# A change to a kernel

A Trainium2 kernel in raw Bass. Each change is traced through the code before it is run; then its result is given, and at the end why.

## The inputs

From the reference program:

~~~python
D_MODEL = 1024
BATCH = 1
SEQ = 256
DEPTH = 1
BLOCK = 128
A_GROUPS = 4
A_GROUP_DIM = 128
A_WIDTH = A_GROUPS * A_GROUP_DIM
B_HEADS = 4
B_QK_DIM = 64
B_V_DIM = 2 * B_QK_DIM
B_QK_WIDTH = B_HEADS * 2 * B_QK_DIM
B_WIDTH = B_HEADS * B_V_DIM
C_HEADS = 8
C_HEAD_DIM = 64
C_WIDTH = C_HEADS * C_HEAD_DIM
N_BRANCHES = 3
GATE_WIDTH = N_BRANCHES * D_MODEL
IN_SPLITS = (A_WIDTH, A_WIDTH, B_QK_WIDTH, B_QK_WIDTH, B_WIDTH, C_WIDTH, C_WIDTH, C_WIDTH, GATE_WIDTH)
IN_WIDTH = 2 * A_WIDTH + 2 * B_QK_WIDTH + B_WIDTH + 3 * C_WIDTH + GATE_WIDTH
N_EXPERTS = 16
N_GROUPS = 4
EXPERTS_PER_GROUP = N_EXPERTS // N_GROUPS
TOP_K = 2
D_FF_EXPERT = 512
EPS = 1e-6
kernel_name = "hybrid_gated_gmlp_diffattn_stickbreak_groupmoe"
_drawn_inputs = setup_inputs
def setup_inputs(seed: int = 0) -> dict:
    key = jax.random.key(seed)
    ks = jax.random.split(key, 20)
    f32 = jnp.float32
    resid = (2 * DEPTH) ** -0.5
    nrm = lambda k, shape, s: jax.random.normal(k, shape, dtype=f32) * s
    return {
        "x": nrm(ks[0], (BATCH, SEQ, D_MODEL), 1.0),
        "norm_mix_gain": 1.0 + nrm(ks[1], (DEPTH, D_MODEL), 0.02),
        "w_in": nrm(ks[2], (DEPTH, D_MODEL, IN_WIDTH), D_MODEL ** -0.5),
        "gmlp_w_s": nrm(ks[3], (DEPTH, A_GROUPS, BLOCK, BLOCK), BLOCK ** -0.5),
        "gmlp_b_s": 1.0 + nrm(ks[4], (DEPTH, A_GROUPS, BLOCK), 0.02),
        "gmlp_v_gain": 1.0 + nrm(ks[5], (DEPTH, A_WIDTH), 0.02),
        "diff_lambda": nrm(ks[6], (DEPTH, 4, B_QK_DIM), 0.1),
        "diff_subln_gain": 1.0 + nrm(ks[7], (DEPTH, B_V_DIM), 0.02),
        "w_up_a": nrm(ks[8], (DEPTH, A_WIDTH, D_MODEL), A_WIDTH ** -0.5),
        "w_up_b": nrm(ks[9], (DEPTH, B_WIDTH, D_MODEL), B_WIDTH ** -0.5),
        "w_up_c": nrm(ks[10], (DEPTH, C_WIDTH, D_MODEL), C_WIDTH ** -0.5),
        "w_out": nrm(ks[11], (DEPTH, D_MODEL, D_MODEL), D_MODEL ** -0.5 * resid),
        "norm_ffn_gain": 1.0 + nrm(ks[12], (DEPTH, D_MODEL), 0.02),
        "router_w": nrm(ks[13], (D_MODEL, N_EXPERTS), D_MODEL ** -0.5),
        "router_bias": nrm(ks[14], (N_EXPERTS,), 0.01),
        "moe_w1": nrm(ks[15], (DEPTH, N_EXPERTS, D_MODEL, D_FF_EXPERT), D_MODEL ** -0.5),
        "moe_w3": nrm(ks[16], (DEPTH, N_EXPERTS, D_MODEL, D_FF_EXPERT), D_MODEL ** -0.5),
        "moe_w2": nrm(ks[17], (DEPTH, N_EXPERTS, D_FF_EXPERT, D_MODEL), D_FF_EXPERT ** -0.5 * resid),
        "final_gain": 1.0 + nrm(ks[18], (D_MODEL,), 0.02),
    }
def setup_inputs(seed=0):
    import zlib
    import numpy as np
    out = dict(_drawn_inputs(seed))
    spreads = {}
    factors = {'norm_mix_gain': 2.781,
     'gmlp_b_s': 19.294,
     'gmlp_v_gain': 27.903,
     'final_gain': 24.51,
     'diff_lambda': 5.671,
     'diff_subln_gain': 64.0,
     'norm_ffn_gain': 8.0,
     'router_bias': 4.012}
    for name, (base, spread) in spreads.items():
        noise = np.random.default_rng([zlib.crc32(name.encode()), seed]).standard_normal(out[name].shape)
        drawn = base * np.exp(spread * noise) if base else spread * noise
        out[name] = __import__('jax').numpy.asarray(drawn.astype(out[name].dtype))
    for name, factor in factors.items():
        out[name] = (out[name] * factor).astype(out[name].dtype)
    return out
~~~

## The kernel

This version passes the check below. Parts that the changes do not touch are left out, as marked.

~~~python
from contextlib import ExitStack
import concourse.bass as bass
import concourse.mybir as mybir
F32 = mybir.dt.float32
F32R = mybir.dt.float32r
I32 = mybir.dt.int32
ALU = mybir.AluOpType
ACT = mybir.ActivationFunctionType
AX = mybir.AxisListType
P = 128
EPS = 1e-6
LAMBDA_INIT = 0.8 - 0.6
MASKED = -1e30
def trunk(nc, x, norm_mix_gain, w_in, gmlp_w_s, gmlp_b_s, gmlp_v_gain, diff_lambda, diff_subln_gain,
          w_up_a, w_up_b, w_up_c, w_out, norm_ffn_gain, router_w, router_bias,
          moe_w1, moe_w3, moe_w2, final_gain, out):
    T, D = x.shape[1], x.shape[2]
    TT, KD = T // P, D // P
    NG = gmlp_w_s.shape[1]
    AW = NG * P
    BH, BQ = 4, 64
    CH, CD = 8, 64
    E = router_w.shape[1]
# ... lines 24 to 27 left out
    PAIRS = E // 2
    J = 64
# ... lines 30 to 33 left out
    RING, MIX_RING = 8, 4
    W1_SLOTS, W3_SLOTS, W2_SLOTS = ((4, 5), (1, 2)), (0, 3), (6, 7)
    CW = 512
    UA, VA, QB, KB, VB, QC, KC, VC = range(8)
    PROJ = [QB, KB, VB, QC, KC, VC, VA, UA]
# ... lines 39 to 41 left out
    chunks = [w_in_v[:, :, c * CW:(c + 1) * CW] for c in PROJ]
    gate_chunk, up_chunk = {}, {}
    for name, c0, up in BRANCHES:
        gate_chunk[name] = (len(chunks), len(chunks) + 2)
        up_chunk[name] = len(chunks) + 1
        chunks += [w_in_v[:, :, c0 * CW:(c0 + 1) * CW], up[0].rearrange("(k p) n -> p k n", p=P),
                   w_in_v[:, :, (c0 + 1) * CW:(c0 + 2) * CW]]
# ... lines 49 to 70 stand in the diff
    TIMELINE += [("c_sums", 6), ("c_sums", 7), ("c_logits", 6), ("c_logits", 7), ("a_gelu", 0), ("gate", (0, 0)),
                 ("c_values", 6), ("c_values", 7), ("gate", (0, 1)), ("gate", (0, 2)), ("a_mix", 0)]
    TIMELINE += [("gate", (0, d)) for d in range(3, KD)]
    TIMELINE += [("gate", (b, d)) for b in (1, 2) for d in range(KD)]
    with ExitStack() as ctx:
        def sb(name, shape, dt=F32):
            return ctx.enter_context(nc.sbuf_tensor(name, shape, dt))
# ... lines 78 to 84 stand in the diff
        ring = at("ring", [P, RING, 4096], 0, F32)
        shared = MIX_RING * SLOT
        w_hi = [at(f"w_hi{b}", [P, KD, HALF], shared + b * SLOT // 2) for b in range(2)]
        w_lo = [at(f"w_lo{b}", [P, KD, HALF], shared + SLOT + b * SLOT // 2) for b in range(2)]
        x_hi = at("x_hi", [P, KD, T], shared + 2 * SLOT)
        x_lo = at("x_lo", [P, KD, T], shared + 2 * SLOT + SLOT // 2)
        b_bias = at("b_bias", [P, BH, W3], shared + 3 * SLOT, F32)
        o_b = at("o_b", [P, TT, BH, P], shared + 3 * SLOT + 4 * BH * W3, F32)
        prob = at("prob", [P, 4, W3], shared + 3 * SLOT + 4 * (BH * W3 + TT * BH * P), F32)
# ... lines 94 to 100 stand in the diff
        qcT = work[:, 3072:4096].rearrange("p (h t) -> p h t", t=T)
        kcT = work[:, 4096:5120].rearrange("p (h t) -> p h t", t=T)
        vc = work[:, 5120:6144].rearrange("p (a n) -> p a n", a=TT)
# ... lines 104 to 110 stand in the diff
        ye = work[:, 2048:3072]
        heT = work[:, 3072:3584].rearrange("p (f j) -> p f j", j=2 * J)
# ... lines 113 to 119 stand in the diff
        lam_in = sb("lam_in", [P, 4, BQ])
        b_row = sb("b_row", [1, NG * P])
        rw = sb("rw", [P, KD, E])
        ffn_gain = sb("ffn_gain", [P, KD])
        rbias = sb("rbias", [P, E])
        wsT = sb("wsT", [P, NG, P])
        ident = sb("ident", [P, P])
        ones = sb("ones", [P, P])
        from_here = sb("from_here", [P, P])
        before = sb("before", [P, P])
# ... lines 130 to 136 left out
        ws = o_b[:, 0, :, :]
# ... lines 138 to 142 left out
        PAIR, ODD, NTH, UP_TO = range(4)
        plan_f = sb("plan_f", [P, 4, PASSES + 1])
        plan = sb("plan", [1, 4, PASSES + 1], I32)
        sums = sb("sums", [P, 3, 2 * PAIRS])
# ... lines 147 to 154 stand in the diff
        ws_masked = sem("ws_masked")
        bias_scaled, bias_masked = sem("bias_scaled"), sem("bias_masked")
        act_stat, dve_stat = sem("act_stat"), sem("dve_stat")
        xn_ready = sem("xn_ready")
        turned = sem("turned")
        turn_taken_a, turn_taken_d = sem("turn_taken_a"), sem("turn_taken_d")
        ws_turned, wsT_ready = sem("ws_turned"), sem("wsT_ready")
        w_hi_ready, w_lo_ready = sem("w_hi_ready"), sem("w_lo_ready")
        proj_done = sem("proj_done")
        pj_taken = [sem("pj_taken0"), sem("pj_taken1")]
        b_scored, b_max, b_exp, b_comb, b_diff, b_turned, b_turn_taken = (
            sem(n) for n in ("b_scored", "b_max", "b_exp", "b_comb", "b_diff", "b_turned", "b_turn_taken"))
        b_ov, b_ov_a, b_ov_d, b_normed, b_nturned, b_ready = (
            sem(n) for n in ("b_ov", "b_ov_a", "b_ov_d", "b_normed", "b_nturned", "b_ready"))
        c_scored, c_z, c_ln, c_sp, c_summed, c_lo, c_prob, c_ov, c_ready = (
# ... lines 170 to 177 stand in the diff
            sem(n) for n in ("routed", "aff_exp", "masked", "chosen_ready", "pos_done", "planned"))
        stored = sem("stored")
        events = [sem(n) for n in ("sel", "gated", "gathered", "xg_a", "xg_d", "w1_done", "w3_done", "silu", "he",
                                   "he_turned", "heT", "gt_turned", "gt", "y_done", "ye_a", "ye_d", "scattered")]
        (sel_ready, gated_ready, gathered, xg_a, xg_d, w1_done, w3_done, silu_ready, he_ready,
# ... lines 183 to 198 stand in the diff
        def before_experts(j):
            return len([i for i in range(NC) if i % MIX_RING == j]) if j < MIX_RING else 0
        SS, MS, RS, NRS = 0, 8, 16, 20
        LAMP, LAME, NLAM = 24, 26, 28
        NMAX, SUM, COEF = 32, 40, 48
        SSB, MSB, RSB = 56, 64, 72
# ... lines 205 to 210 stand in the diff
            dst = {UA: uT, VA: va, QB: qbT, KB: kbT, VB: vb, QC: qcT, KC: kcT, VC: vc}[PROJ[c]]
            if PROJ[c] in (VA, VB, VC):
                return dst[:, :, half * HALF:(half + 1) * HALF]
            return dst[:, 2 * half:2 * half + 2, :]
        def bank_view(c, half):
            return bank[:, PJ + half, :].rearrange("p (h t) -> p h t", t=T)
# ... lines 217 to 219 left out
            with eng.Fori(0, passes) as n:
                expert_pass(n)
        def planned_value(eng, row, n, lo, hi):
            return eng.value_load(plan[0:1, row, bass.ds(n, 1)], min_val=lo, max_val=hi)
# ... lines 224 to 230 stand in the diff
                sp.dma_start(ring[:, j, :].rearrange("p (k n) -> p k n", n=matrix.shape[3]),
                             matrix[0, idx].rearrange("(k p) n -> p k n", p=P)).then_inc(slot_full[j], 16)
            for i in range(NC):
                if i == gate_chunk["C"][1]:
                    sp.wait_ge(b_max, BH)
                    sp.wait_ge(c_ov, CH)
                    sp.wait_ge(b_nturned, 2)
                    sp.wait_ge(act_stat, 7)
# ... lines 239 to 258 stand in the diff
            def after_pair(p, odd, w1_too):
                passes = planned_value(sp, UP_TO, p, 1, PASSES)
                sp.wait_ge(w3_done, passes + 1)
                for e in range(2):
                    expert_chunk(W3_SLOTS[e], moe_w3, 2 * p + 2 + e)
                sp.wait_ge(y_done, 2 * passes + 1)
                for e in range(2):
                    expert_chunk(W2_SLOTS[e], moe_w2, 2 * p + 2 + e)
                if w1_too:
                    sp.wait_ge(w1_done, passes + 1)
                    for e in range(2):
                        expert_chunk(W1_SLOTS[odd][e], moe_w1, 2 * p + 4 + e)
            sp.wait_ge(planned, 1)
            with sp.Fori(0, PAIRS // 2 - 1) as pp:
                for odd in range(2):
                    after_pair(pp * 2 + odd, odd, True)
# ... lines 275 to 281 stand in the diff
        def _(pool):
            pool.memset(ident[:, :], 0.0).then_inc(pool_step, 1)
            pool.wait_ge(pool_step, 1)
            pool.affine_select(out=ident[:, :], in_=ident[:, :], compare_op=ALU.not_equal, fill=1.0, base=0,
# ... lines 286 to 293 left out
                               pattern=[[-1, P]], channel_multiplier=1).then_inc(consts_pool, 1)
            pool.affine_select(out=before[:, :], in_=ones[:, :], compare_op=ALU.is_gt, fill=0.0, base=0,
                               pattern=[[1, P]], channel_multiplier=-1).then_inc(consts_pool, 1)
            for c in (0, 2):
# ... lines 298 to 303 stand in the diff
                                   pattern=[[0, NG], [-1, P]], channel_multiplier=1).then_inc(ws_masked, 1)
                pool.wait_ge(bias_scaled, BH)
                pool.affine_select(out=b_bias[:, :, 0:P], in_=b_bias[:, :, 0:P], compare_op=ALU.is_ge, fill=MASKED,
                                   base=0, pattern=[[0, BH], [-1, P]], channel_multiplier=1)\
                    .then_inc(bias_masked, 1)
                pool.affine_select(out=b_bias[:, :, P:W3], in_=b_bias[:, :, P:W3], compare_op=ALU.is_ge, fill=MASKED,
# ... lines 310 to 317 stand in the diff
                pool.tensor_tensor(w_lo[q % 2][:, :, :], w_half(q), w_hi[q % 2][:, :, :].bitcast(F32),
                                   ALU.subtract).then_inc(w_lo_ready, 1)
                if q == 0:
                    masks()
                    pool.wait_ge(xn_ready, TT)
                    pool.dma_start(gain[:, :], norm_ffn_gain[0].partition_broadcast(P)).then_inc(ld_ffn, 16)
            pool.wait_ge(ld_small, 16 * 7)
            pool.tensor_tensor(rw[:, :, :], rw[:, :, :], ffn_gain[:, :].unsqueeze(2).to_broadcast([P, KD, E]),
                               ALU.mult).then_inc(rw_scaled, 1)
            pool.wait_ge(xn2_ready, TT)
            pool.dma_start(gain[:, :], final_gain.partition_broadcast(P)).then_inc(ld_final, 16)
        @block.scalar
        def _(act):
            def square_sum(src, dst, width):
                act.activation(scratch_of(width), src, ACT.Square, accum_out=dst).then_inc(act_stat, 1)
            def scratch_of(width):
                return scratch[:, 0:width]
# ... lines 335 to 356 stand in the diff
            sqrt(col(RS, TT), col(MS, TT), 2)
            for g in range(4):
                act.wait_ge(turned, g + 1)
                act.activation(x_hi[:, 2 * g:2 * g + 2, :], bank[:, SC + g, :].rearrange("p (k t) -> p k t", t=T),
                               ACT.Copy).then_inc(turn_taken_a, 1)
            act.preload_act_table_set("natural_log_exp_and_others")
            def proj(c, half):
                if half or PROJ[c] in (UA, VA):
                    return
                act.wait_ge(proj_done, 2 * c + 1)
                act.activation(proj_dst(c, half), bank_view(c, half), ACT.Copy).then_inc(pj_taken[0], 1)
            def b_scores(h):
                q = h % 2
                act.wait_ge(b_max, h + 1)
                for m in range(2):
                    for blk, (lo, hi) in enumerate(((0, P), (P, W3))):
                        act.activation(prob[:, 2 * q + m, lo:hi], prob[:, 2 * q + m, lo:hi], ACT.Exp,
                                       bias=col(NMAX + 4 * q + 2 * blk + m),
                                       accum_out=col(SUM + 4 * q + 2 * blk + m)).then_inc(b_exp, 1)
                if h == 0:
                    act.wait_ge(dve_stat, 4)
                    act.activation(col(LAME, 2), col(LAMP, 2), ACT.Exp).then_inc(act_stat, 1)
            def b_turn(h):
# ... lines 380 to 382 left out
                act.activation(diffT[:, h % 2, :], bank[:, TR, 0:W3], ACT.Copy).then_inc(b_turn_taken, 1)
            def b_values(h):
# ... lines 385 to 390 left out
            def b_norm(_):
                sqrt(col(RSB, TT * BH), col(MSB, TT * BH), 6)
            def b_done(_):
# ... lines 394 to 417 left out
            def a_gelu_(_):
                act.wait_ge(pj_taken[0], 8)
                act.wait_ge(pj_taken[1], 8)
# ... lines 421 to 424 left out
                for a in range(TT):
                    if a:
                        act.wait_ge(act_stat, 6)
                    act.activation(mix_scratch, va[:, a, :], ACT.Square,
                                   accum_out=col(SSV + a)).then_inc(act_stat, 1)
                sqrt(col(RSV, TT), col(MSV, TT), 8)
            def gate_(b, d):
                n = KD * b + d
                act.wait_ge(proj_done, 16 + n + 1)
                if n >= 2:
                    act.wait_ge(up_taken, n - 1)
                act.activation(gate[:, n % 2, :], bank[:, PJ + n % 2, 0:T], ACT.Sigmoid)\
                   .then_inc(pj_taken[n % 2], 1)
# ... lines 438 to 443 left out
            def turned_rows(half, a):
                act.wait_ge(turned2, 2 * a + 1)
                act.activation(hT[:, 0:4, a * P:(a + 1) * P], bank[:, SC + 2 * a, :].rearrange("p (k t) -> p k t", t=P),
                               ACT.Copy).then_inc(turn2_a, 1)
# ... lines 448 to 454 stand in the diff
            sqrt(col(RS, TT), col(MS, TT), 10)
            act.preload_act_table_set("natural_log_exp_and_others")
            act.wait_ge(routed, 1)
            act.wait_ge(nrs_ready, 1)
            for a in range(TT):
                act.activation(rt[:, 0, a * E:(a + 1) * E], bank[:, SC, a * E:(a + 1) * E], ACT.Exp,
                               scale=col(NRS + a)).then_inc(aff_exp, 1)
# ... lines 462 to 482 left out
            act.wait_ge(act_stat, 11)
            for a in range(TT):
                if a:
                    act.wait_ge(act_stat, 11 + a)
                act.activation(scratch_of(D).rearrange("p (b n) -> p b n", b=2), bank[:, a:4:2, :], ACT.Square,
                               accum_out=col(SS + a)).then_inc(act_stat, 1)
# ... lines 489 to 491 left out
        def _(dve):
# ... lines 493 to 497 left out
            def mean_inverse(dst, src, width):
                stat(dve.tensor_scalar(dst, src, 1.0 / width, EPS, ALU.mult, ALU.add))
                stat(dve.reciprocal(dst, dst))
# ... lines 501 to 540 stand in the diff
                    dve.wait_ge(bias_masked, 2)
                dve.wait_ge(b_scored, h + 1)
                p2 = prob[:, 2 * q:2 * q + 2, :]
                for m in range(2):
                    dve.scalar_tensor_tensor(out=prob[:, 2 * q + m, :], in0=bank[:, SC + m, 0:W3], scalar=B_SCALE,
                                             in1=b_bias[:, h, :], op0=ALU.mult, op1=ALU.add).then_inc(b_comb, 1)
# ... lines 547 to 553 left out
            def b_combine(h):
                q = h % 2
                if h == 0:
                    dve.wait_ge(ld_small, 16 * 7)
# ... lines 558 to 562 left out
                    dve.wait_ge(act_stat, 4)
                    dve.scalar_tensor_tensor(out=col(NLAM), in0=col(LAME + 1), scalar=-LAMBDA_INIT, in1=col(LAME),
                                             op0=ALU.add, op1=ALU.subtract).then_inc(consts_dve, 1)
# ... lines 566 to 586 left out
            def b_values(h):
# ... lines 588 to 590 left out
            def b_norm(_):
# ... lines 592 to 598 left out
            def b_done(_):
# ... lines 600 to 619 left out
            def a_gelu_(_):
                dve.wait_ge(act_stat, 7)
                mean_inverse(col(MSV, TT), col(SSV, TT), AW)
                dve.wait_ge(act_stat, 8)
                for a in range(TT):
                    dve.scalar_tensor_tensor(out=va[:, a, :], in0=va[:, a, :], scalar=col(RSV + a),
                                             in1=v_gain[:, :], op0=ALU.mult, op1=ALU.mult).then_inc(a_vn, 1)
# ... lines 627 to 633 left out
            def gate_(b, d):
# ... lines 635 to 637 left out
                dve.wait_ge(pj_taken[n % 2], 8 + n // 2 + 1)
                dve.wait_ge(up_done, n + 1)
                if b == 0:
                    dve.tensor_tensor(mergedT[:, d, :], gate[:, n % 2, :], bank[:, UP + n % 2, 0:T], ALU.mult)\
                       .then_inc(up_taken, 1)
                else:
                    dve.tensor_tensor(gated_up[:, n % 2, :], gate[:, n % 2, :], bank[:, UP + n % 2, 0:T], ALU.mult)\
                       .then_inc(up_taken, 1)
                    dve.wait_ge(up_taken, n + 1)
                    if b == 2:
# ... lines 648 to 653 stand in the diff
            for step, i in TIMELINE:
                if step in STEPS:
                    STEPS[step](i)
            def turned_rows(a):
# ... lines 658 to 671 stand in the diff
            dve.wait_ge(act_stat, 11)
            dve.tensor_scalar(col(NRS, TT), col(RS, TT), -1.0, None, ALU.mult).then_inc(nrs_ready, 1)
            dve.wait_ge(ld_ffn, 16)
            for a in range(TT):
                dve.scalar_tensor_tensor(out=xn[:, a, :], in0=h_sb[:, a, :], scalar=col(RS + a),
                                         in1=gain[:, :], op0=ALU.mult, op1=ALU.mult).then_inc(xn2_ready, 1)
# ... lines 678 to 688 left out
            def small(i, n):
# ... lines 690 to 774 left out
            for i, shift in enumerate((1, 2, 4)):
                src = sums[:, i, :]
                dst = sums[:, i + 1, PAIRS:] if i < 2 else plan_f[:, UP_TO, 0:PAIRS]
# ... lines 778 to 792 left out
            dve.scalar_tensor_tensor(out=odd_row, in0=odd_row, scalar=-2.0, in1=pair_row,
                                     op0=ALU.mult, op1=ALU.add).then_inc(masked, 1)
# ... lines 795 to 798 left out
            def expert_pass(n):
# ... lines 800 to 806 left out
                dve.tensor_tensor(he, silu, bank[:, 7, :], ALU.mult).then_inc(he_ready, 1)
# ... lines 808 to 813 left out
            for a in range(TT):
                dve.wait_ge(act_stat, 12 + a)
                mean_inverse(col(MS + a), col(SS + a), D)
            dve.wait_ge(ld_final, 16)
            for a in range(TT):
# ... lines 819 to 857 stand in the diff
                pe.wait_ge(w_hi_ready, q + 1)
                if c:
                    pe.wait_ge(pj_taken[half], c)
                products(bank[:, PJ + half, :], q, (0, 1), PROJ[c] in (VA, VB, VC)).then_inc(proj_done, 1)
            def b_scores(h):
# ... lines 863 to 869 stand in the diff
                    rows = slice(m * BQ, (m + 1) * BQ)
                    pe.matmul(bank[:, SC + m, 0:P], qbT[rows, h, 0:P], kbT[rows, h, 0:P], start=True, stop=True)
                    ins = pe.matmul(bank[:, SC + m, P:W3], qbT[rows, h, P:T], kbT[rows, h, :], start=True, stop=True)
# ... lines 873 to 878 stand in the diff
                    ins = pe.transpose(bank[:, TR, i * P:(i + 1) * P], diff[:, h % 2, i * P:(i + 1) * P], ident[:, :])
                ins.then_inc(b_turned, 1)
            def b_values(h):
                pe.wait_ge(b_turn_taken, h + 1)
                if h == 0:
                    pe.wait_ge(pj_taken[0], 3)
                    pe.wait_ge(pj_taken[1], 3)
# ... lines 886 to 892 left out
            def b_done(_):
                pe.wait_ge(b_normed, 1)
                pe.wait_ge(b_turn_taken, BH)
# ... lines 896 to 900 left out
            def c_scores(h):
                if h == 0:
                    pe.wait_ge(pj_taken[0], 5)
                    pe.wait_ge(pj_taken[1], 5)
                    pe.wait_ge(b_max, BH)
                if h >= 2:
                    pe.wait_ge(c_z, h - 1)
                rows, t = slice((h % 2) * CD, (h % 2 + 1) * CD), h // 2
# ... lines 909 to 921 left out
            def c_values(h):
# ... lines 923 to 929 left out
                rows, t = slice((h % 2) * CD, (h % 2 + 1) * CD), h // 2
                o = (t % 2) * T
                a, v = prob[:, h % 4, :], slice(h * CD, (h + 1) * CD)
                pe.matmul(bank[rows, OV, o:o + T], vc[:, 0, v], a[:, 0:T], start=True, stop=False,
                          skip_group_check=True)
                pe.matmul(bank[rows, OV, o + P:o + T], vc[:, 1, v], a[:, T:W3], start=False, stop=True,
                          skip_group_check=True).then_inc(c_ov, 1)
            def a_mix(_):
                pe.wait_ge(a_vn, TT)
                pe.wait_ge(c_z, CH)
                for a in range(TT):
                    for g in range(NG):
                        dst = bank[:, SC + a, g * P:(g + 1) * P]
# ... lines 943 to 945 left out
            def gate_(b, d):
# ... lines 947 to 949 left out
                pe.wait_ge(w_hi_ready, q + 1)
                pe.wait_ge(pj_taken[n % 2], 8 + n // 2)
                products(bank[:, PJ + n % 2, 0:T], q, (d % 2,), False).then_inc(proj_done, 1)
                if d == 0:
                    pe.wait_ge(*full_at(uc))
# ... lines 955 to 957 left out
                else:
                    pe.wait_ge(up_taken, n - 1)
# ... lines 960 to 963 left out
                ins.then_inc(up_done, 1)
            STEPS = {"proj": lambda i: proj(*i), "ws_turn": ws_turn, "b_scores": b_scores, "b_turn": b_turn,
                     "b_values": b_values, "b_done": b_done, "c_scores": c_scores, "c_sums": c_sums, "c_values": c_values,
                     "a_mix": a_mix, "gate": lambda i: gate_(*i)}
            for step, i in TIMELINE:
# ... lines 969 to 994 stand in the diff
                pe.wait_ge(turn2_a, a + 1)
                pe.wait_ge(turn2_d, a + 1)
                for k in range(KD):
# ... lines 998 to 1017 left out
            def two_experts(dst, lhsT, rhs, tiles):
                for k in range(tiles):
                    for e in range(2):
                        last = pe.matmul(bank[e * J:(e + 1) * J, dst, :], lhsT[:, k, e * J:(e + 1) * J],
# ... lines 1022 to 1090 left out
~~~

## The check

Each version is built for the chip and then run in the instruction-level simulator with its race detector on. The run must end, and the outputs must be finite and agree with the reference within bounds. A version can fail by a data race, a semaphore race, a deadlock, NaN or inf, wrong values, a read of memory that it has not written, or a refusal by the build. The simulator fills memory that was never written with NaN and refuses most reads of bytes that still belong to an earlier tile.

## Change 1, to the kernel above

~~~diff
--- before.py
+++ after.py
@@ -49,22 +49,23 @@
     out_chunk = len(chunks)
     chunks += [w_out_v[:, :, n * CW:(n + 1) * CW] for n in range(D // CW)]
     NC = len(chunks)
-    w_in_order = [i for i in range(out_chunk) if i not in up_chunk.values()]
+    split_order = [i for i in range(NC) if i not in up_chunk.values()]
+    NH_IN = 2 * len([i for i in split_order if i < out_chunk])
     HALF = CW // 2
-    NH = 2 * len(w_in_order)
+    NH = 2 * len(split_order)
     assert D // CW == 2 and F == CW and PAIRS % 2 == 0
-    TIMELINE = [("proj", (0, 0)), ("proj", (0, 1)), ("ws_turn", 0), ("proj", (1, 0)), ("proj", (1, 1)), ("b_scores", 0),
+    TIMELINE = [("proj", (0, 0)), ("proj", (0, 1)), ("proj", (1, 0)), ("proj", (1, 1)), ("ws_turn", 0), ("b_scores", 0),
                 ("proj", (2, 0)), ("b_combine", 0), ("proj", (2, 1))]
     for h in range(BH - 1):
         TIMELINE += [("b_turn", h), ("b_scores", h + 1), ("proj", (3 + h, 0)), ("b_values", h),
                      ("b_combine", h + 1), ("proj", (3 + h, 1))]
     TIMELINE += [("b_turn", BH - 1), ("c_scores", 0), ("c_scores", 1), ("c_keep", 0), ("c_keep", 1),
-                 ("proj", (6, 0)), ("b_values", BH - 1)]
+                 ("proj", (6, 0)), ("b_values", BH - 1), ("b_norm", 0)]
     for q in range(3):
         TIMELINE += [("c_sums", 2 * q), ("c_sums", 2 * q + 1), ("c_scores", 2 * q + 2), ("c_scores", 2 * q + 3),
                      ("c_logits", 2 * q), ("c_logits", 2 * q + 1), ("c_keep", 2 * q + 2), ("c_keep", 2 * q + 3)]
         if q == 0:
-            TIMELINE += [("b_norm", 0), ("proj", (6, 1)), ("b_done", 0)]
+            TIMELINE += [("proj", (6, 1)), ("b_done", 0)]
         else:
             TIMELINE += [("proj", (7, q - 1))]
         TIMELINE += [("c_values", 2 * q), ("c_values", 2 * q + 1)]
@@ -78,7 +79,7 @@
         def sem(name):
             return ctx.enter_context(nc.semaphore(name))
         base = (nc.sbuf_base + 31) // 32 * 32
-        ring_slab = sb("ring_slab", [P, RING * 4096])
+        ring_slab = sb("ring_slab", [P, RING * 4096 + 8192])
         SLOT = 4096 * 4
         def at(name, shape, offset, dt=F32R):
             return nc.alloc_sbuf_tensor_at(name, shape, dt, offset=base + offset)
@@ -94,7 +95,7 @@
         h_sb = sb("h_sb", [P, TT, D])
         xn = sb("xn", [P, TT, D])
         mergedT = xn[:, :, :].rearrange("p a (b t) -> p (a b) t", t=T)
-        work = sb("work", [P, 8192])
+        work = at("work", [P, 8192], RING * SLOT, F32)
         qbT = work[:, 0:1024].rearrange("p (h t) -> p h t", t=T)
         kbT = work[:, 1024:2048].rearrange("p (h t) -> p h t", t=T)
         vb = work[:, 2048:3072].rearrange("p (a n) -> p a n", a=TT)
@@ -104,7 +105,7 @@
         va = work[:, 6144:7168].rearrange("p (a n) -> p a n", a=TT)
         uT = work[:, 7168:8192].rearrange("p (g t) -> p g t", t=T)
         yT = {"A": uT, "B": qbT, "C": qcT}
-        hT = work[:, 0:2048].rearrange("p (k t) -> p k t", t=T)
+        hT = work[:, 6144:8192].rearrange("p (k t) -> p k t", t=T)
         xgT = work[:, 0:1024].rearrange("p (k j) -> p k j", j=2 * J)
         silu = work[:, 1024:1024 + F]
         he = work[:, 1536:1536 + F]
@@ -113,7 +114,9 @@
         sel = work[:, 4096:4352]
         gated = work[:, 4352:4608]
         gatedT = work[:, 4608:4864]
-        scratch = work[:, 6144:7168]
+        scratch = work[:, 3072:4096]
+        merged_hi = at("merged_hi", [P, KD, T], RING * SLOT + 4 * 1024)
+        merged_lo = at("merged_lo", [P, KD, T], RING * SLOT + 4 * 4096)
         gain = sb("gain", [P, D])
         v_gain = sb("v_gain", [P, AW])
         sub_gain = sb("sub_gain", [P, 1])
@@ -147,8 +150,9 @@
         bank = ctx.enter_context(nc.psum_tensor("bank", [P, 8, 512], F32))
         PJ, UP, SC, TR, OV = 0, 2, 4, 6, 7
         slot_full = [sem(f"slot_full{s}") for s in range(RING)]
-        ld_x, ld_gain, ld_small, ld_ws, ld_ffn, ld_final = (
-            sem(n) for n in ("ld_x", "ld_gain", "ld_small", "ld_ws", "ld_ffn", "ld_final"))
+        ld_x = [sem(f"ld_x{a}") for a in range(TT)]
+        ld_gain, ld_small, ld_ws, ld_ffn, ld_final, first_half = (
+            sem(n) for n in ("ld_gain", "ld_small", "ld_ws", "ld_ffn", "ld_final", "first_half"))
         consts_pool, consts_dve = sem("consts_pool"), sem("consts_dve")
         ident_ready, rw_scaled = sem("ident_ready"), sem("rw_scaled")
         pool_step = sem("pool_step")
@@ -170,8 +174,8 @@
             sem(n) for n in ("c_scored", "c_z", "c_ln", "c_sp", "c_summed", "c_lo", "c_prob", "c_ov", "c_ready"))
         c_abs = sem("c_abs")
         a_gelu, a_vn, a_mixed, a_ready = (sem(n) for n in ("a_gelu", "a_vn", "a_mixed", "a_ready"))
-        up_done, gate_sig, up_taken, merged = (sem(n) for n in ("up_done", "gate_sig", "up_taken", "merged"))
-        out_done, h_ready = sem("out_done"), sem("h_ready")
+        up_done, gate_sig, up_taken, merged, merged_split = (sem(n) for n in ("up_done", "gate_sig", "up_taken", "merged", "merged_split"))
+        out_done, h_ready, rows_ready = sem("out_done"), sem("h_ready"), sem("rows_ready")
         xn2_ready, turned2, turn2_a, turn2_d = (sem(n) for n in ("xn2_ready", "turned2", "turn2_a", "turn2_d"))
         nrs_ready, finished = sem("nrs_ready"), sem("finished")
         routed, aff_exp, masked, chosen_ready, pos_done, planned = (
@@ -183,16 +187,18 @@
          he_turned, heT_ready, gt_turned, gt_ready, y_done, ye_a, ye_d, scattered) = events
         def full_at(i):
             return slot_full[i % MIX_RING], 16 * (i // MIX_RING + 1)
+        def half_at(q):
+            return full_at(split_order[q // 2]) if q else (first_half, 16)
         def half_read(q):
             n = q - 2 * len(PROJ)
+            if q >= NH_IN:
+                return out_done, TT * (q - NH_IN + 1)
             return proj_done, q + 1 if n < 0 else 2 * len(PROJ) + 2 * (n + 1)
         def w_half(q):
-            return slot(w_in_order[q // 2], KD)[:, :, (q % 2) * HALF:(q % 2 + 1) * HALF]
+            return slot(split_order[q // 2], KD)[:, :, (q % 2) * HALF:(q % 2 + 1) * HALF]
         def read_at(i):
-            if i >= out_chunk:
-                return out_done, 2 * (TT - 1) + i - out_chunk + 1
-            if i in w_in_order:
-                return w_lo_ready, 2 * w_in_order.index(i) + 2
+            if i in split_order:
+                return w_lo_ready, 2 * split_order.index(i) + 2
             return up_done, KD * ((i - len(PROJ)) // 3 + 1)
         def slot(i, k):
             return ring[:, i % MIX_RING, :].rearrange("p (k n) -> p k n", k=k)
@@ -205,6 +211,8 @@
         SSV, MSV, RSV = 80, 82, 84
         def col(c, n=1):
             return st[:, c:c + n]
+        def out_view(q, a):
+            return bank[:, 2 * (q // 2) + a, (q % 2) * HALF:(q % 2 + 1) * HALF]
         mix_scratch = o_b[:, :, :, :].rearrange("p a h n -> p (a h n)")[:, 0:AW]
         sub_gain_scaled = st[:, 90:91]
         def proj_dst(c, half):
@@ -224,7 +232,8 @@
         block = ctx.enter_context(nc.Block())
         @block.sync
         def _(sp):
-            sp.dma_start(h_sb[:, :, :], x[0].rearrange("(a p) d -> p a d", p=P)).then_inc(ld_x, 16)
+            for a in range(TT):
+                sp.dma_start(h_sb[:, a, :], x[0, a * P:(a + 1) * P, :]).then_inc(ld_x[a], 16)
             for event in events:
                 sp.sem_inc(event, 1)
             def expert_chunk(j, matrix, idx):
@@ -239,20 +248,25 @@
                     expert_chunk(W2_SLOTS[1], moe_w2, 1)
                 if i >= MIX_RING:
                     sp.wait_ge(*read_at(i - MIX_RING))
-                sp.dma_start(ring[:, i % MIX_RING, :].rearrange("p (k n) -> p k n", n=chunks[i].shape[2]),
-                             chunks[i]).then_inc(slot_full[i % MIX_RING], 16)
+                dst = slot(i, chunks[i].shape[1])
+                if i == 0:
+                    sp.dma_start(dst[:, :, 0:HALF], chunks[i][:, :, 0:HALF]).then_inc(first_half, 16)
+                    sp.dma_start(dst[:, :, HALF:CW], chunks[i][:, :, HALF:CW]).then_inc(slot_full[0], 16)
+                else:
+                    sp.dma_start(dst, chunks[i]).then_inc(slot_full[i % MIX_RING], 16)
             def mixer_left(j):
                 if j < MIX_RING:
                     sp.wait_ge(*read_at(max(i for i in range(NC) if i % MIX_RING == j)))
                 else:
-                    sp.wait_ge(*half_read(NH - 1))
+                    sp.wait_ge(*half_read(NH_IN - 1 if j == W2_SLOTS[0] else NH - 1))
+            for e in range(2):
+                mixer_left(W3_SLOTS[e])
+                expert_chunk(W3_SLOTS[e], moe_w3, e)
+            mixer_left(W2_SLOTS[0])
+            expert_chunk(W2_SLOTS[0], moe_w2, 0)
             for e in range(2):
                 mixer_left(W1_SLOTS[0][e])
                 expert_chunk(W1_SLOTS[0][e], moe_w1, e)
-            for e in range(2):
-                mixer_left(W3_SLOTS[e])
-                expert_chunk(W3_SLOTS[e], moe_w3, e)
-            expert_chunk(W2_SLOTS[0], moe_w2, 0)
             for e in range(2):
                 mixer_left(W1_SLOTS[1][e])
                 expert_chunk(W1_SLOTS[1][e], moe_w1, 2 + e)
@@ -275,7 +289,7 @@
             with sp.Fori(PAIRS - 2, PAIRS - 1) as p:
                 after_pair(p, 0, False)
             for a in range(TT):
-                sp.wait_ge(h_ready, TT + a + 1)
+                sp.wait_ge(rows_ready, a + 1)
                 sp.dma_start(out[0, a * P:(a + 1) * P, :], xn[:, a, :]).then_inc(stored, 16)
             sp.wait_ge(stored, 16 * TT)
         @block.gpsimd
@@ -298,6 +312,18 @@
                 pool.affine_select(out=c_mask[:, c * P:(c + 1) * P], in_=c_mask[:, c * P:(c + 1) * P],
                                    compare_op=ALU.is_gt, fill=MASKED, base=0, pattern=[[1, P]],
                                    channel_multiplier=-1).then_inc(consts_pool, 1)
+            def rows(ap):
+                return ap.partition_broadcast(P)
+            pool.dma_start(ws, gmlp_w_s[0].rearrange("g t s -> t g s")).then_inc(ld_ws, 16)
+            small = [(lam_in[:, :, :], rows(diff_lambda[0])), (v_gain[:, :], rows(gmlp_v_gain[0])),
+                     (sub_gain[:, :], diff_subln_gain[0].rearrange("(p a) -> p a", a=1)),
+                     (b_row[:, :], gmlp_b_s[0:1].rearrange("a g t -> a (g t)")),
+                     (rw[:, :, :], router_w.rearrange("(k p) e -> p k e", p=P)),
+                     (rbias[:, :], rows(router_bias))]
+            for dst, src in small:
+                pool.dma_start(dst, src).then_inc(ld_small, 16)
+            pool.dma_start(ffn_gain[:, :], norm_ffn_gain[0].rearrange("(k p) -> p k", p=P),
+                           allow_slow_non_contiguous=True).then_inc(ld_small, 16)
             def masks():
                 pool.wait_ge(ld_ws, 16)
                 pool.affine_select(out=ws, in_=ws, compare_op=ALU.is_ge, fill=0.0, base=0,
@@ -310,8 +336,7 @@
                                    base=P, pattern=[[0, BH], [-1, 2 * P]], channel_multiplier=1)\
                     .then_inc(bias_masked, 1)
             for q in range(NH):
-                i = w_in_order[q // 2]
-                pool.wait_ge(*full_at(i))
+                pool.wait_ge(*half_at(q))
                 pool.wait_ge(w_hi_ready, q + 1)
                 if q >= 2:
                     pool.wait_ge(*half_read(q - 2))
@@ -335,22 +360,10 @@
             def sqrt(dst, src, need):
                 act.wait_ge(dve_stat, need)
                 act.activation(dst, src, ACT.Sqrt).then_inc(act_stat, 1)
-            def rows(ap):
-                return ap.partition_broadcast(P)
-            act.dma_start(gain[:, :], rows(norm_mix_gain[0])).then_inc(ld_gain, 16)
-            act.dma_start(ws, gmlp_w_s[0].rearrange("g t s -> t g s")).then_inc(ld_ws, 16)
-            small = [(lam_in[:, :, :], rows(diff_lambda[0])), (v_gain[:, :], rows(gmlp_v_gain[0])),
-                     (sub_gain[:, :], diff_subln_gain[0].rearrange("(p a) -> p a", a=1)),
-                     (b_row[:, :], gmlp_b_s[0:1].rearrange("a g t -> a (g t)")),
-                     (rw[:, :, :], router_w.rearrange("(k p) e -> p k e", p=P)),
-                     (rbias[:, :], rows(router_bias))]
-            for dst, src in small:
-                act.dma_start(dst, src).then_inc(ld_small, 16)
-            act.dma_start(ffn_gain[:, :], norm_ffn_gain[0].rearrange("(k p) -> p k", p=P),
-                          allow_slow_non_contiguous=True).then_inc(ld_small, 16)
+            act.dma_start(gain[:, :], norm_mix_gain[0].partition_broadcast(P)).then_inc(ld_gain, 16)
             act.preload_act_table_set("sqrt_and_others")
-            act.wait_ge(ld_x, 16)
-            for a in range(TT):
+            for a in range(TT):
+                act.wait_ge(ld_x[a], 16)
                 if a:
                     act.wait_ge(act_stat, a)
                 square_sum(h_sb[:, a, :], col(SS + a), D)
@@ -448,7 +461,7 @@
             act.preload_act_table_set("sqrt_and_others")
             act.wait_ge(merged, 2 * KD)
             for a in range(TT):
-                act.wait_ge(h_ready, a + 1)
+                act.wait_ge(h_ready, 7 + a)
                 act.wait_ge(act_stat, 8 + a)
                 square_sum(h_sb[:, a, :], col(SS + a), D)
                 turned_rows(0, a)
@@ -501,40 +514,38 @@
             def split(q):
                 if q >= NH:
                     return
-                dve.wait_ge(*full_at(w_in_order[q // 2]))
+                dve.wait_ge(*half_at(q))
                 if q >= 2:
                     dve.wait_ge(*half_read(q - 2))
                 dve.tensor_copy(w_hi[q % 2][:, :, :], w_half(q)).then_inc(w_hi_ready, 1)
-            dve.wait_ge(act_stat, 2)
-            mean_inverse(col(MS, TT), col(SS, TT), D)
-            dve.wait_ge(act_stat, 3)
-            dve.wait_ge(ld_gain, 16)
-            for a in range(TT):
-                dve.scalar_tensor_tensor(out=xn[:, a, :], in0=h_sb[:, a, :], scalar=col(RS + a),
-                                         in1=gain[:, :], op0=ALU.mult, op1=ALU.mult).then_inc(xn_ready, 1)
             dve.wait_ge(pool_step, 6)
             dve.tensor_copy(dist, dist_i).then_inc(consts_dve, 1)
             dve.tensor_copy(iota[:, :], iota_i[:, :]).then_inc(consts_dve, 1)
             dve.wait_ge(consts_dve, 2)
             for h in range(BH):
                 dve.tensor_scalar(b_bias[:, h, :], dist, -SLOPES[h], None, ALU.mult).then_inc(bias_scaled, 1)
+            dve.wait_ge(act_stat, 2)
+            mean_inverse(col(MS, TT), col(SS, TT), D)
+            dve.wait_ge(act_stat, 3)
+            dve.wait_ge(ld_gain, 16)
+            for a in range(TT):
+                dve.scalar_tensor_tensor(out=xn[:, a, :], in0=h_sb[:, a, :], scalar=col(RS + a),
+                                         in1=gain[:, :], op0=ALU.mult, op1=ALU.mult).then_inc(xn_ready, 1)
+            split(0)
             for g in range(4):
                 dve.wait_ge(turn_taken_a, g + 1)
                 dve.tensor_tensor(x_lo[:, 2 * g:2 * g + 2, :],
                                   bank[:, SC + g, :].rearrange("p (k t) -> p k t", t=T),
                                   x_hi[:, 2 * g:2 * g + 2, :].bitcast(F32), ALU.subtract).then_inc(turn_taken_d, 1)
-                if g == 1:
-                    split(0)
             split(1)
             def ws_turn(_):
                 dve.wait_ge(ws_turned, 1)
-                dve.tensor_copy(wsT[:, :, :], bank[:, SC, :].rearrange("p (g t) -> p g t", t=P)).then_inc(wsT_ready, 1)
+                dve.tensor_copy(wsT[:, :, :], bank[:, TR, :].rearrange("p (g t) -> p g t", t=P)).then_inc(wsT_ready, 1)
             def proj(c, half):
+                if half or PROJ[c] in (UA, VA):
+                    dve.wait_ge(proj_done, 2 * c + half + 1)
+                    dve.tensor_copy(proj_dst(c, half), bank_view(c, half)).then_inc(pj_taken[half], 1)
                 split(2 * c + half + 2)
-                if not half and PROJ[c] not in (UA, VA):
-                    return
-                dve.wait_ge(proj_done, 2 * c + half + 1)
-                dve.tensor_copy(proj_dst(c, half), bank_view(c, half)).then_inc(pj_taken[half], 1)
             def b_scores(h):
                 q = h % 2
                 if h == 0:
@@ -648,6 +659,12 @@
                         dve.wait_ge(merged, d + 1)
                     dve.tensor_tensor(mergedT[:, d, :], mergedT[:, d, :], gated_up[:, n % 2, :], ALU.add)\
                        .then_inc(merged, 1)
+                if b == 2:
+                    dve.wait_ge(merged, KD + d + 1)
+                    dve.tensor_copy(merged_hi[:, d, :], mergedT[:, d, :]).then_inc(merged_split, 1)
+                    dve.wait_ge(merged_split, 2 * d + 1)
+                    dve.tensor_tensor(merged_lo[:, d, :], mergedT[:, d, :], merged_hi[:, d, :].bitcast(F32),
+                                      ALU.subtract).then_inc(merged_split, 1)
             STEPS = {"proj": lambda i: proj(*i), "ws_turn": ws_turn, "b_scores": b_scores, "b_combine": b_combine, "b_values": b_values,
                      "b_norm": b_norm, "b_done": b_done, "c_scores": c_scores, "c_keep": c_keep,
                      "c_logits": c_logits, "a_gelu": a_gelu_, "a_mix": a_mix, "gate": lambda i: gate_(*i)}
@@ -658,14 +675,13 @@
                 dve.wait_ge(turned2, 2 * a + 2)
                 dve.tensor_copy(hT[:, 4:8, a * P:(a + 1) * P],
                                 bank[:, SC + 2 * a + 1, :].rearrange("p (k t) -> p k t", t=P)).then_inc(turn2_d, 1)
-            for a in range(TT):
-                for n in range(2):
-                    dve.wait_ge(out_done, 2 * a + n + 1)
-                    ins = dve.tensor_tensor(h_sb[:, a, n * CW:(n + 1) * CW], h_sb[:, a, n * CW:(n + 1) * CW],
-                                            bank[:, 2 * n + a, :], ALU.add)
-                    if a and n == 0:
-                        turned_rows(0)
-                ins.then_inc(h_ready, 1)
+            for q in range(4):
+                for a in range(TT):
+                    dve.wait_ge(out_done, TT * q + a + 1)
+                    dve.tensor_tensor(h_sb[:, a, q * HALF:(q + 1) * HALF], h_sb[:, a, q * HALF:(q + 1) * HALF],
+                                      out_view(q, a), ALU.add).then_inc(h_ready, 1)
+                split(NH_IN + q + 2)
+            turned_rows(0)
             dve.wait_ge(act_stat, 10)
             mean_inverse(col(MS, TT), col(SS, TT), D)
             turned_rows(1)
@@ -819,39 +835,38 @@
                 dve.wait_ge(act_stat, 14 + a)
                 dve.scalar_tensor_tensor(out=xn[:, a, :].rearrange("p (b n) -> p b n", b=2), in0=bank[:, a:4:2, :],
                                          scalar=col(RS + a), in1=gain[:, :].rearrange("p (b n) -> p b n", b=2),
-                                         op0=ALU.mult, op1=ALU.mult).then_inc(h_ready, 1)
+                                         op0=ALU.mult, op1=ALU.mult).then_inc(rows_ready, 1)
         @block.tensor
         def _(pe):
-            pe.wait_ge(xn_ready, TT)
             pe.wait_ge(ident_ready, 1)
-            for g in range(4):
-                for i in range(4):
-                    k, a = 2 * g + i // 2, i % 2
-                    ins = pe.transpose(bank[:, SC + g, i * P:(i + 1) * P], xn[:, a, k * P:(k + 1) * P], ident[:, :])
-                ins.then_inc(turned, 1)
-            pe.wait_ge(turn_taken_d, 4)
+            for a in range(TT):
+                pe.wait_ge(xn_ready, a + 1)
+                for k in range(KD):
+                    ins = pe.transpose(bank[:, SC + k // 2, (k % 2) * T + a * P:(k % 2) * T + (a + 1) * P],
+                                       xn[:, a, k * P:(k + 1) * P], ident[:, :])
+                    if a and k % 2:
+                        ins.then_inc(turned, 1)
+            pe.wait_ge(turn_taken_a, 4)
             def ws_turn(_):
                 pe.wait_ge(ws_masked, 1)
+                pe.wait_ge(turn_taken_d, 4)
                 for g in range(NG):
-                    ins = pe.transpose(bank[:, SC, g * P:(g + 1) * P], ws[:, g, :], ident[:, :])
+                    ins = pe.transpose(bank[:, TR, g * P:(g + 1) * P], ws[:, g, :], ident[:, :])
                 ins.then_inc(ws_turned, 1)
             def products(dst, q, tiles, stationary_x):
                 b = q % 2
-                first = True
-                for w, xs in ((w_hi[b], (x_hi, x_lo)), (w_lo[b], (x_hi,))):
-                    if w is w_lo[b]:
+                parts = ((w_hi[b], x_hi), (w_hi[b], x_lo), (w_lo[b], x_hi))
+                for part, (w, xp) in enumerate(parts):
+                    if q == 0 and part == 1:
+                        pe.wait_ge(turn_taken_d, 4)
+                    if part == 2:
                         pe.wait_ge(w_lo_ready, q + 1)
                     for i, m in enumerate(tiles):
                         for k in range(KD):
-                            for xp in xs:
-                                last = w is w_lo[b] and k == KD - 1
-                                if stationary_x:
-                                    ins = pe.matmul(dst[:, i * T:(i + 1) * T], xp[:, k, m * P:(m + 1) * P], w[:, k, :],
-                                                    start=first, stop=last, skip_group_check=True)
-                                else:
-                                    ins = pe.matmul(dst[:, i * T:(i + 1) * T], w[:, k, m * P:(m + 1) * P], xp[:, k, :],
-                                                    start=first, stop=last, skip_group_check=True)
-                                first = False
+                            lhsT, rhs = ((xp[:, k, m * P:(m + 1) * P], w[:, k, :]) if stationary_x else
+                                         (w[:, k, m * P:(m + 1) * P], xp[:, k, :]))
+                            ins = pe.matmul(dst[:, i * T:(i + 1) * T], lhsT, rhs, start=(part + i + k == 0),
+                                            stop=(part == 2 and k == KD - 1), skip_group_check=True)
                 return ins
             def proj(c, half):
                 q = 2 * c + half
@@ -863,7 +878,6 @@
                 if h == 0:
                     pe.wait_ge(pj_taken[0], 2)
                     pe.wait_ge(pj_taken[1], 2)
-                    pe.wait_ge(wsT_ready, 1)
                 else:
                     pe.wait_ge(b_max, h)
                 for m in range(2):
@@ -873,6 +887,8 @@
                 ins.then_inc(b_scored, 1)
             def b_turn(h):
                 pe.wait_ge(b_diff, h + 1)
+                if h == 0:
+                    pe.wait_ge(wsT_ready, 1)
                 if h >= 1:
                     pe.wait_ge(b_turn_taken, h)
                 for i in range(3):
@@ -969,26 +985,32 @@
                 if step in STEPS:
                     STEPS[step](i)
             def turn_rows(a):
-                pe.wait_ge(h_ready, a + 1)
+                pe.wait_ge(h_ready, 7 + a)
                 for b in range(2):
                     for i in range(4):
                         k = 4 * b + i
                         ins = pe.transpose(bank[:, SC + 2 * a + b, i * P:(i + 1) * P],
                                            h_sb[:, a, k * P:(k + 1) * P], ident[:, :])
                     ins.then_inc(turned2, 1)
-            pe.wait_ge(merged, 2 * KD)
-            pe.wait_ge(up_taken, 3 * KD)
+            pe.wait_ge(pj_taken[0], 8 + 3 * KD // 2)
+            pe.wait_ge(pj_taken[1], 8 + 3 * KD // 2)
             pe.wait_ge(a_ready, TT)
-            for a in range(TT):
-                for n in range(2):
-                    pe.wait_ge(*full_at(out_chunk + n))
-                    w = slot(out_chunk + n, KD)
+            for q in range(4):
+                if q == 2:
+                    pe.wait_ge(up_taken, 3 * KD)
+                w = q % 2
+                pe.wait_ge(w_hi_ready, NH_IN + q + 1)
+                pe.wait_ge(w_lo_ready, NH_IN + q + 1)
+                for a in range(TT):
+                    rows = slice(a * P, (a + 1) * P)
                     for k in range(KD):
-                        ins = pe.matmul(bank[:, 2 * n + a, :], mergedT[:, k, a * P:(a + 1) * P], w[:, k, :],
-                                        start=(k == 0), stop=(k == KD - 1))
+                        if q == 0 and a == 0:
+                            pe.wait_ge(merged_split, 2 * k + 2)
+                        for part, (mp, wp) in enumerate(((merged_hi, w_hi), (merged_lo, w_hi), (merged_hi, w_lo))):
+                            ins = pe.matmul(out_view(q, a), mp[:, k, rows], wp[w][:, k, :],
+                                            start=(k + part == 0), stop=(k == KD - 1 and part == 2))
                     ins.then_inc(out_done, 1)
-                    if a and n == 0:
-                        turn_rows(0)
+            turn_rows(0)
             turn_rows(1)
             pe.wait_ge(rw_scaled, 1)
             for a in range(TT):
~~~

### Trace

1. Hunks in order.
- `split_order` now includes output chunks; `NH_IN`, `NH` and TIMELINE change (`ws_turn` later, `b_norm` earlier).
- `ring_slab` grows by 8192 floats. `work` sits at `RING * SLOT`; `hT` and `scratch` move; `merged_hi/lo` are new.
- `ld_x` is per tile; `first_half`, `merged_split` and `rows_ready` are new.
- `half_read` and `read_at` change; `half_at` and `out_view` are new.
- Sync: x by tile, chunk 0 in halves, expert loads reordered, stores wait `rows_ready`.
- Pool: takes over the small loads; its split loop uses `half_at`.
- Scalar: waits per x tile, later `h_ready, 7 + a`.
- Vector: bias first, `ws_turn` from TR, evacuation before split, merged split, residual add by quarters.
- Tensor: transposes by row tile, products by part, moved `wsT_ready`, output projection by quarters.

2. Counts. Chunks are 8 + 9 + 2 = 19, with `out_chunk` 17 and up chunks 9, 12, 15. `split_order` has 16 entries, so `NH_IN` = 28 and `NH` = 32. `half_read(27)`: n = 11, giving `proj_done` 40 = 16 + 24 gates. `half_read(28)` is `out_done` 2 and `half_read(31)` is 8, the total of four quarters by two tiles. These counts agree.

3. Who calls `split(28)` and `split(29)`? The gate's split line is left out. The output loop calls `split(NH_IN + q + 2)`, so 30 and 31, then 32 and 33 return at once. The old gate calls must have run two halves ahead, which yields 28 and 29 once `NH` is 32; the printed lines show no contrary count.

4. First load. Chunk 0 increments `first_half` for columns 0:256 and `slot_full[0]` for 256:512. `half_at(0)` waits on the first and `half_at(1)` on the second. Chunk 4 waits `w_lo_ready` 2, which follows both reads, so slot 0 is not reused early and its second increment is ordered.

5. Expert slots. Slot 0 last held chunk 16, position 13, `w_lo_ready` 28. Slot 3 last held chunk 15, `up_done` 24. Slot 6 holds `x_hi/x_lo`, last read at `proj_done` 40. Slots 4 and 5 hold `w_hi/w_lo`, last read at `out_done` 8. Slots 1 and 2 held chunks 17 and 18: `w_lo_ready` 30 and 32. Each wait covers the last reader.

6. Memory of `work`. `merged_hi` covers floats 1024:3072 (old `kbT`, `vb`) and `merged_lo` 4096:6144 (`kcT`, `vc`). Neither touches `qbT` 0:1024, `qcT` 3072:4096 or `uT` 7168:8192, which feed the up products. Branch 2 writes them only after `up_done`, later on the tensor queue than attention. `scratch` shares `qcT`: its first use ends before `act_stat` 2, its second starts after `h_ready` 7. At the end it shares `heT`, whose matmuls precede the finished output. `hT` over `va/uT` is written after `turned2`. Slab growth equals the removed `work`.

7. Could the moved small loads deadlock Pool? `masks()` waits `ld_ws`, issued earlier on Pool, and `bias_scaled`, now produced before the normalisation. Six loads plus `ffn_gain` give `16 * 7`. No cycle appears.

8. Start of the tensor stream. Bank SC+g is complete when its a = 1, odd k transpose increments `turned`; Scalar then Vector read it in order. Product 0 waits `turn_taken_d, 4` before its `x_lo` part. `ws_turn` writes bank 6 after that same wait, and `b_turn(0)` waits `wsT_ready` before writing bank 6. `b_scores(0)` uses banks 4 and 5, already free. Closed.

9. Products. Only part = i = k = 0 has `start=True`; the second tile finds cleared bits in its columns and overwrites. The three terms match the old set, so values hold.

10. Vector's `proj` waits `proj_done` q+1 and then `split(q+2)` waits `half_read(q)`, the same value. `b_norm` stays after `b_values(3)` on both engines, so `act_stat` numbering 5, 6, 7 is kept.

11. Merged split. At b = 2, d = 0 the copy makes `merged_split` 1 and the subtraction 2; at d = 7, 15 and 16. The projection waits `2 * k + 2` before each k. Writes and reads are ordered; `merged_hi`, `merged_lo` and both weights are F32R.

12. Output banks. `out_view(q, a)` is bank `2 * (q // 2) + a`, columns `(q % 2) * HALF`. (0,0) is bank 0 columns 0:256, (0,1) bank 1, (1,0) bank 0 columns 256:512, (1,1) bank 1 columns 256:512; (2,a) and (3,a) repeat this on banks 2 and 3. Entry waits `pj_taken` 20 = 8 + 12 and `up_taken` 24 free these banks from the gates.

13. Is Vector's read of (0,0) ordered before the write of (1,0)? Vector waits `out_done` 1, reads bank 0 columns 0:256 and increments `h_ready`. The tensor engine goes through (0,1) to q = 1 and waits only `w_hi_ready` 30 and `w_lo_ready` 30. Those come from half 29, split before the residual adds because the loop itself supplies only 30 and 31. No `h_ready` wait stands there. So the write to bank 0 is unordered with the read of bank 0.

14. Middle and last trips. For q = 2, `w_hi_ready` 31 follows the q = 0 adds. For q = 3, `w_hi_ready` 32 follows the q = 1 adds, not those of q = 2, so (3,0) writes bank 2 with Vector's read of (2,0) unordered. Bytes are disjoint, and `start=True` clears bits only, so values survive. The Trainium skill's "PSUM — Partial Sum Buffer" says that two engines on one bank and quadrant collide whatever the columns, and asks for a guard by bank. The 24 matmuls of the intervening tile usually give Vector time, but timing is not an order.

15. The end. `h_ready` reaches 7 for tile 0 and 8 for tile 1, matching `7 + a`; `rows_ready` replaces the final counts. Both agree.

16. Values, deadlock and space close. The one place with no closing line is the shared bank between quarter q and q + 1, banks 0 to 3. A checker that works by bank reports it; one that works by bytes would let it through. The forecast is a PSUM bank conflict, with real doubt on that granularity.

Verdict before the run: it fails with a data race (chance of passing: 46 in 100).

### Result

The version failed with a data race.

~~~text
PsumBankConflict: PSUM bank conflict (core 0): PE WRITE(bank) and the earlier DVE READ(bank) both use PSUM bank 0, partitions 0-31, and nothing orders them: the earlier instruction is DVE instruction #198 and engine PE is only synchronized with DVE instructions through #197.
Prior Instruction I-1235 : DVE TensorTensor wait:S[out_done]>=1 out=[dt.float32@h_sb_set:[[2048, 128], [1, 256]]] in=[dt.float32@h_sb_set:[[2048, 128], [1, 256]], dt.float32@bank_set:[[4096, 128], [1, 256]]] op=AluOpType.add  update:S[h_ready]++1
Current Instruction I-3344 :  PE Matmult wait:S[w_lo_ready]>=30 out=[dt.float32@bank_set+256:[[4096, 128], [1, 256]]] in=[dt.float32r@w_hi1_51_set:[[2048, 128], [1, 256]], dt.float32r@merged_hi_60_set:[[2048, 128], [1, 128]]] start_tensor_calc=True stop_tensor_calc=False tile_size=(128, 128) tile_position=(0, 0) 
~~~

## Trying a fix

Step 13 found it: DVE #198 is the add waiting `out_done` 1, and the PE matmul on `bank+256`, waiting `w_lo_ready` 30, is (1,0). Step 14 names the q = 3 twin. Each odd quarter must wait the `h_ready` count of the same tile's preceding add.

~~~diff
--- before.py
+++ after.py
@@ -1003,4 +1003,6 @@
                 pe.wait_ge(w_lo_ready, NH_IN + q + 1)
                 for a in range(TT):
+                    if q % 2:
+                        pe.wait_ge(h_ready, TT * (q - 1) + a + 1)
                     rows = slice(a * P, (a + 1) * P)
                     for k in range(KD):
~~~

The new waits are `h_ready` 1 and 2 for q = 1 and 5 and 6 for q = 3. Each counted add needs only an `out_done` from the preceding quarter, and the splits before it need earlier ones, so no cycle forms. Banks 0 to 3 then have ordered readers and writers. The remaining risk is a fault that this one hid in the moved regions, the router or the expert loads. Chance of passing: 82 in 100.

The patched version passed the check.

The run confirms that the printed conflict is gone and that no other fault shows; the patched version was not run on a chip. The patch cures the fault. The pass does not test the q = 3 waits alone. It gives up only starting an odd tile while its bank is read. "Each odd quarter must wait" is too strong: a separate bank per tile would also keep the two engines apart.

## Why change 1 failed

The rule comes from the message and the Trainium skill's "PSUM — Partial Sum Buffer": a conflict goes by bank and quadrant, so disjoint columns do not help. The old kernel was protected by `bank[:, 2 * n + a, :]`, a whole bank per tile. On a chip, by that page, a real overlap raises `PSUM_COLLISION`, ends with status 1004 and mostly gives the reader wrong data.

The trace in hindsight. The forecast was right, and step 13 decided it with the same pair of accesses as the message.

Step 12 is false in "Entry waits `pj_taken` 20 = 8 + 12 and `up_taken` 24": the `up_taken` wait stands at `q == 2`, not at entry. Step 14 is false in "so values survive": by the PSUM page a colliding read mostly returns wrong data.

Step 3 rested on the left-out gate split, which no message prints. The result settles step 16's doubt: the checker works by bank. Step 14's second place, (3,0) against the read of (2,0) in bank 2, is real by the code though not reported, and the patched version orders it too.

To carry over. When a change makes two output tiles share a PSUM bank and quadrant, check that the other engine's read of the first tile is ordered either before the second tile's matmuls or after them; disjoint columns do not remove the conflict, and here the wait on the weights did not supply that order.
